# A change to a kernel

A Trainium2 kernel in Tile. Each change is traced through the code before it is run; then its result is given, and at the end why.

## The inputs

From the reference program:

~~~python
D_MODEL = 1024
BATCH = 1
SEQ = 256
DEPTH = 1
CHUNK = 64
Q_BLOCK = 128
EPS = 1e-6
ROPE_THETA = 10000.0
DA_HEADS = 4
DA_HEAD_DIM = 64
DA_V_DIM = 2 * DA_HEAD_DIM
DA_QK_WIDTH = DA_HEADS * 2 * DA_HEAD_DIM
DA_WIDTH = DA_HEADS * DA_V_DIM
HG_HEADS = 4
HG_KEY_DIM = 128
HG_V_DIM = 128
HG_WIDTH = HG_HEADS * HG_KEY_DIM
N_BRANCHES = 2
IN_SPLITS = [DA_QK_WIDTH, DA_QK_WIDTH, DA_WIDTH,
             HG_WIDTH, HG_WIDTH, HG_HEADS * HG_V_DIM, HG_HEADS * HG_V_DIM,
             D_MODEL, D_MODEL]
IN_COLS = sum(IN_SPLITS)
N_EXPERTS = 32
TOP_K = 4
D_EXPERT = D_MODEL
SWIGLU_LIMIT = 7.0
SWIGLU_ALPHA = 1.702
MOE_BLOCK = 256
kernel_name = "hybrid_diffattn_hgrn2_moe_block"
_drawn_inputs = setup_inputs
def setup_inputs(seed: int = 0) -> dict:
    key = jax.random.key(seed)
    ks = jax.random.split(key, 32)
    nrm = lambda k, shape, s: jax.random.normal(k, shape, jnp.float32) * s
    gain = lambda k, shape: 1.0 + 0.05 * jax.random.normal(k, shape, jnp.float32)
    L, D, E = DEPTH, D_MODEL, N_EXPERTS
    return {
        "x": nrm(ks[0], (BATCH, SEQ, D), 1.0),
        "c": nrm(ks[1], (BATCH, D), 1.0),
        "w_mod": nrm(ks[2], (L, D, 6 * D), 0.5 * D ** -0.5),
        "b_mod": nrm(ks[3], (L, 6 * D), 0.02),
        "norm_pre_mix": gain(ks[4], (L, D)),
        "norm_post_mix": gain(ks[5], (L, D)),
        "w_in": nrm(ks[6], (L, D, IN_COLS), D ** -0.5),
        "da_lambda_q1": nrm(ks[7], (L, DA_HEAD_DIM), 0.1),
        "da_lambda_k1": nrm(ks[8], (L, DA_HEAD_DIM), 0.1),
        "da_lambda_q2": nrm(ks[9], (L, DA_HEAD_DIM), 0.1),
        "da_lambda_k2": nrm(ks[10], (L, DA_HEAD_DIM), 0.1),
        "da_subln": gain(ks[11], (L, DA_V_DIM)),
        "hg_lb_logits": nrm(ks[12], (L + 1, HG_WIDTH), 0.1),
        "hg_norm": gain(ks[13], (L, HG_V_DIM)),
        "w_branch_a": nrm(ks[14], (L, DA_WIDTH, D), DA_WIDTH ** -0.5),
        "w_branch_b": nrm(ks[15], (L, HG_HEADS * HG_V_DIM, D), (HG_HEADS * HG_V_DIM) ** -0.5),
        "w_out": nrm(ks[16], (L, D, D), D ** -0.5),
        "norm_pre_ffn": gain(ks[17], (L, D)),
        "norm_post_ffn": gain(ks[18], (L, D)),
        "router_w": nrm(ks[19], (L, D, E), D ** -0.5),
        "router_b": nrm(ks[20], (L, E), 0.01),
        "w_gate_up": nrm(ks[21], (L, E, D, 2 * D_EXPERT), D ** -0.5),
        "b_gate_up": nrm(ks[22], (L, E, 2 * D_EXPERT), 0.02),
        "w_down": nrm(ks[23], (L, E, D_EXPERT, D), D_EXPERT ** -0.5),
        "b_down": nrm(ks[24], (L, E, D), 0.02),
    }
def setup_inputs(seed=0):
    import zlib
    import numpy as np
    out = dict(_drawn_inputs(seed))
    spreads = {}
    factors = {'da_lambda_q1': 2.699,
     'da_lambda_k1': 3.796,
     'da_lambda_q2': 8.0,
     'da_lambda_k2': 7.882,
     'hg_lb_logits': 5.893,
     'norm_post_ffn': 3.997,
     'router_b': 3.634,
     'b_gate_up': 8.0,
     'b_down': 8.0}
    for name, (base, spread) in spreads.items():
        noise = np.random.default_rng([zlib.crc32(name.encode()), seed]).standard_normal(out[name].shape)
        drawn = base * np.exp(spread * noise) if base else spread * noise
        out[name] = __import__('jax').numpy.asarray(drawn.astype(out[name].dtype))
    for name, factor in factors.items():
        out[name] = (out[name] * factor).astype(out[name].dtype)
    return out
~~~

## The kernel

This version passes the check below. Parts that the changes do not touch are left out, as marked.

~~~python
import math
from collections import deque
from contextlib import ExitStack, nullcontext
import numpy as np
import concourse.bass as bass
import concourse.tile as tile
from concourse import mybir
from concourse.masks import make_identity
from concourse._compat import with_exitstack
F32 = mybir.dt.float32
F32R = mybir.dt.float32r
BF16 = mybir.dt.bfloat16
I32 = mybir.dt.int32
AF = mybir.ActivationFunctionType
ALU = mybir.AluOpType
AX = mybir.AxisListType
ET = mybir.EngineType
PSUM = bass.MemoryType.PSUM
P = 128
D = 1024
S = 256
KD = D // P
NT = S // P
NE = 32
TOPK = 4
DFF = 1024
H = 4
EPS = 1e-6
LIMIT = 7.0
# ... lines 30 to 40 stand in the diff
LASTS = 27
NEG = float(np.finfo(np.float32).min)
@with_exitstack
def kernel_body(ctx, tc, a, out):
    nc = tc.nc
    const = ctx.enter_context(tc.tile_pool(name="const", bufs=1, side="left"))
    arena = ctx.enter_context(tc.tile_pool(name="arena", bufs=1, side="left"))
    small = ctx.enter_context(tc.tile_pool(name="small", bufs=4, side="left"))
    lctx = ExitStack()
    late = lctx.enter_context(tc.tile_pool(name="late", bufs=1, side="right"))
    psa = ctx.enter_context(tc.tile_pool(name="psa", bufs=4, space=PSUM))
    psb = ctx.enter_context(tc.tile_pool(name="psb", bufs=2, space=PSUM))
    psc = ctx.enter_context(tc.tile_pool(name="psc", bufs=2, space=PSUM))
    def bank(pool, *shape):
        t = pool.tile([P, 512], F32, name="bank")
        if not shape:
            return t
        if len(shape) == 2:
            return t[:, : shape[0] * shape[1]].rearrange("p (a b) -> p a b", b=shape[1])
        return t[:, : shape[0]]
    piece = lambda i, dt=F32: (arena if i < NA else mo).tile([P, 2048], dt, name="piece", tag=f"ar{i}", bufs=1)
    held = {}
    def ar(i):
        if i not in held:
            held[i] = piece(i)
        return held[i]
    slots = deque()
    def use(*pieces):
        slots.clear()
        slots.extend(pieces)
    def chunk(src, *shape):
        v = part(spot(), 0, *shape)
        nc.sync.dma_start(v, src)
        return v
    def spot():
        slots.rotate(-1)
        return piece(slots[-1])
    def part(t, off, *shape):
        t = ar(t) if isinstance(t, int) else t
        v = t[:, off : off + int(np.prod(shape))]
        if len(shape) == 2:
            return v.rearrange("p (a b) -> p a b", b=shape[1])
        if len(shape) == 3:
            return v.rearrange("p (a b c) -> p a b c", b=shape[1], c=shape[2])
        return v
# ... lines 86 to 92 left out
    def split(v, n, m, order=False):
        hi = late.tile([P, 2048], F32R, name="hi", bufs=3).rearrange("p (a b) -> p a b", b=m)
        (seq if order else now)(A, lambda: nc.scalar.copy(hi, v))
# ... lines 96 to 99 left out
    def split_between(v, m, before):
        hi = late.tile([P, 2048], F32R, name="hi", bufs=3).rearrange("p (a b) -> p a b", b=m)
        lo = piece(parts[0], F32R).rearrange("p (a b) -> p a b", b=m)
        parts.rotate(-1)
        for i in range(2):
            before(i)
            h = slice(2 * i, 2 * i + 2)
            seq(A, lambda: nc.scalar.copy(hi[:, h], v[:, h]))
            seq(V, lambda: nc.vector.tensor_tensor(lo[:, h], v[:, h], hi[:, h].bitcast(F32), ALU.subtract))
        return hi, lo
    def mm3(out, lhs, rhs, start, stop):
        (ah, al), (bh, bl) = lhs, rhs
        nc.tensor.matmul(out, ah, bh, start=start, stop=False, skip_group_check=True)
        nc.tensor.matmul(out, ah, bl, start=False, stop=False, skip_group_check=True)
        return nc.tensor.matmul(out, al, bh, start=False, stop=stop, skip_group_check=True)
    rows = lambda ap, r0, n: ap[r0 : r0 + n * P, :].rearrange("(k p) n -> p k n", p=P)
    as_rows = lambda ap: ap.rearrange("(r q) -> r q", q=P)
    one_row = lambda ap: ap.rearrange("(o q) -> o q", o=1)
    x = const.tile([P, NT, D], F32, name="x")
# ... lines 119 to 124 left out
    vec_rows += [(8 * i, 8 * i + 8, n) for i, n in enumerate(("norm_pre_mix", "norm_pre_ffn", "norm_post_mix", "norm_post_ffn"))]
    def mod_loads(h, between=()):
        ws, between = [], list(between)
        for i in range(KD // 2):
            w = part(piece(slots.popleft()), 0, 2, 2, 512)
            for m in range(2):
                nc.sync.dma_start(w[:, m], rows(a["w_mod"], 2 * P * i, 2)[:, :, 512 * (2 * m + h) : 512 * (2 * m + h + 1)])
# ... lines 132 to 138 left out
    ident = const.tile([P, P], F32, name="ident")
    make_identity(nc, ident)
# ... lines 141 to 145 left out
    nc.gpsimd.affine_select(out=lower, in_=ones, pattern=[[1, P]], compare_op=ALU.is_gt, fill=0.0,
                            base=0, channel_multiplier=-1)
    iota = const.tile([P, S + CA], F32, name="iota")
    nc.gpsimd.iota(iota, pattern=[[1, S + CA]], base=1, channel_multiplier=0, allow_small_or_imprecise_dtypes=True)
    xn2 = const.tile([P, NT, D], F32, name="xn2")
    acc = const.tile([P, NT, D], F32, name="acc")
    gw2 = const.tile([P, KD], F32, name="gw2")
    s2 = late.tile([P, D], F32, name="s2")
    bgu = const.tile([96, 2 * DFF], BF16, name="bgu")
    sel = const.tile([96, NE], BF16, name="sel")
# ... lines 156 to 159 left out
    posm = const.tile([P, NT, NE], F32, name="posm")
    gates = const.tile([P, NT, NE], F32, name="gates")
    counts = const.tile([1, NE + 1], I32, name="counts")
    homes = {"s0": (0, 0), "s1": (0, 1024), "s3": (1, 0), "s7": (1, 1024), "s4": (7, 0), "s8": (7, 1024),
             "s2": (s2, 0), "sx0": (xn2[:, 0], 0), "sx1": (xn2[:, 1], 0), "s5": (acc[:, 0], 0), "s6": (acc[:, 1], 0)}
    home = lambda n, *shape: part(*homes[n], *shape)
    t4 = lambda n: home(n, H, S)
    turn = {}
    def rot(n, *shape):
        t, off, size, bufs = {"t0": (4, 0, 512, 2), "t1": (4, 1024, 512, 2), "t2": (5, 0, 512, 2), "at": (5, 1024, 256, 2)}[n]
        turn[n] = (turn.get(n, -1) + 1) % bufs
        return part(t, off + size * turn[n], *shape)
    def rstd_of(ss, n, dim):
        v = small.tile([P, 8], F32, name="rs_v")[:, :n]
        r = small.tile([P, 8], F32, name="rs_r")[:, :n]
        nc.vector.tensor_scalar(v, ss, 1.0 / dim, EPS, ALU.mult, ALU.add)
        nc.gpsimd.tensor_tensor(r, v, mhalf[:, :n], ALU.pow)
        return r
    def square_mean(junk, v, ms):
        return nc.scalar.activation(junk, v, AF.Square, scale=D**-0.5, accum_out=ms)
    def rstd_of_halves(ms, order=False):
        v = small.tile([P, 1], F32, name="rh_v")
        r = small.tile([P, 1], F32, name="rh_r")
        (seq if order else now)(V, lambda: nc.vector.scalar_tensor_tensor(v, ms[:, 0:1], EPS, ms[:, 1:2], ALU.add, ALU.add))
        nc.gpsimd.tensor_tensor(r, v, mhalf[:, 0:1], ALU.pow)
        return r
    pt = bank(psb, KD)
    nc.tensor.transpose(pt, crow, ident[0:KD, 0:KD])
    csil = late.tile([P, KD], F32, name="csil")
    first = nc.scalar.activation(csil, pt, AF.Sigmoid)
    nc.vector.tensor_tensor(csil, pt, csil, ALU.mult)
    csx = late.tile([P, KD, 32], F32, name="csx")
    nc.vector.tensor_copy(csx, csil.unsqueeze(2).to_broadcast([P, KD, 32]))
    ssx = late.tile([P, NT], F32, name="ssx")
    with tc.issue_after(first.ins):
        for t in range(NT):
            nc.scalar.activation(part(2, t * D, D), x[:, t], AF.Square, accum_out=ssx[:, t : t + 1])
    rx = rstd_of(ssx, NT, D)
# ... lines 198 to 200 left out
    def mod_part(pm, i, w):
        for j in range(4):
            last = nc.tensor.matmul(pm[32 * j : 32 * j + 32], csx[:, 2 * i + j % 2], w[:, j // 2, j % 2], start=i == 0, stop=i == KD // 2 - 1)
        return last
    def mod_half(h, pm):
        m = late.tile([P, 512], F32, name="modrow")
        seq(A, lambda: nc.scalar.copy(m, pm))
        ptm = bank(psb, 4, P)
        for i in range(4):
            seq(T, lambda: nc.tensor.transpose(ptm[:, i], m[:, i * P : (i + 1) * P], ident))
        src = ptm.rearrange("p i (m k r) -> p k m i r", m=2, k=2)[..., 0]
        of_half = lambda v: v.rearrange("p (m k) -> p m k", m=2)[:, :, 4 * h : 4 * h + 4]
        seq(V, lambda: nc.vector.tensor_tensor(of_half(modc[:, 0:16]), src[:, 0], of_half(b_sh1_sc1), ALU.add))
        seq(V, lambda: nc.vector.tensor_tensor(of_half(modc[:, 0:16]), of_half(modc[:, 0:16]), src[:, 1], ALU.add))
        ks = slice(4 * h, 4 * h + 4)
        seq(V, lambda: nc.vector.scalar_tensor_tensor(sa1[:, ks], sc1[:, ks], 1.0, npm[:, ks], ALU.add, ALU.mult))
    def transposed_cols(src, kp, pool):
        ph = bank(pool, 2, S)
        for k in range(2):
            for t in range(NT):
                nc.tensor.transpose(ph[:, k, t * P : (t + 1) * P], src[:, t, (2 * kp + k) * P : (2 * kp + k + 1) * P], ident)
        return ph
    hTh, hTl = (part(piece(i, F32R), 0, KD, S) for i in (14, 15))
    def normed(kp, ph, engine):
        f = late.tile([P, 512], F32, name="f", bufs=2).rearrange("p (k s) -> p k s", k=2)
        for i in range(2):
            ki = slice(2 * kp + i, 2 * kp + i + 1)
            if engine is A:
                seq(A, lambda: nc.scalar.activation(f[:, i], ph[:, i], AF.Identity, bias=sh1[:, ki], scale=sa1[:, ki]))
            else:
                seq(V, lambda: nc.vector.tensor_scalar(f[:, i], ph[:, i], sa1[:, ki], sh1[:, ki], ALU.mult, ALU.add))
        return f
    def normed_split(kp, f):
        ks = slice(2 * kp, 2 * kp + 2)
        seq(A, lambda: nc.scalar.copy(hTh[:, ks], f))
        seq(V, lambda: nc.vector.tensor_tensor(hTl[:, ks], f, hTh[:, ks].bitcast(F32), ALU.subtract))
    def win_chunk(i, kh):
        return chunk(rows(a["w_in"], 512 * kh, 4)[:, :, 512 * i : 512 * (i + 1)], 4, 512)
# ... lines 239 to 242 left out
    def proj(w):
        pp = [bank(psa) for t in range(NT)]
        for kh, (wh, wl) in enumerate(w):
            for t in range(NT):
                ts = slice(t * P, (t + 1) * P)
                for k in range(4):
                    K = 4 * kh + k
                    mm3(pp[t], (hTh[:, K, ts], hTl[:, K, ts]), (wh[:, k], wl[:, k]), K == 0, K == KD - 1)
        return pp
    def proj_T(pp, kh, w, hs=range(H), ks=range(4)):
        wh, wl = w
        for h in hs:
            hs = slice(h * P, (h + 1) * P)
            for k in ks:
                K = 4 * kh + k
                last = mm3(pp[h // 2][:, h % 2], (wh[:, k, hs], wl[:, k, hs]), (hTh[:, K], hTl[:, K]), K == 0 and h % 2 == 0, K == KD - 1)
        return last
    pm = bank(psb)
    for i, w in enumerate(mods[:3]):
        seq(T, lambda: mod_part(pm, i, w))
    pt = bank(psb, P)
    seq(T, lambda: nc.tensor.transpose(pt, vec, ident))
    seq(V, lambda: nc.vector.tensor_copy(cols, pt))
# ... lines 266 to 278 left out
    seq(V, lambda: nc.vector.tensor_tensor(lb, lbe[:, 0], lbe[:, 1], ALU.add))
    seq(V, lambda: nc.vector.reciprocal(lb, lb))
    seq(V, lambda: nc.vector.tensor_tensor(lb, lb, lbe[:, 0], ALU.mult))
    seq(V, lambda: nc.vector.tensor_scalar(olb, lb, -1.0, 1.0, ALU.mult, ALU.add))
    seq(T, lambda: mod_part(pm, 3, mods[3]))
    ph = [transposed_cols(xn2, kp, psc) for kp in (0, 1)]
    mod_half(0, pm)
    f = [normed(kp, ph[kp], V) for kp in (0, 1)]
    pf, pq = ([bank(psa, 2, S) for hp in range(2)] for i in range(2))
    use(8, 9, 10)
    wf = split_between(win_chunk(4, 0), 512, lambda kp: normed_split(kp, f[kp]))
# ... lines 290 to 296 left out
    ph = [transposed_cols(xn2, kp, psc) for kp in (2, 3)]
    pm = bank(psb)
# ... lines 299 to 308 left out
    f = [normed(kp, ph[kp - 2], e) for kp, e in ((2, A), (3, V))]
# ... lines 310 to 312 left out
    for i, n in enumerate(("da_lambda_q1", "da_lambda_q2", "da_lambda_k1", "da_lambda_k2")):
# ... lines 314 to 329 left out
    def vec_sum(c0, rest):
# ... lines 331 to 339 left out
        def last():
            if rest is gate1:
                return gate1(ga)
            pc = bank(psb, KD)
# ... lines 344 to 363 left out
    def gate1(ga):
        for n in range(2):
            ns = slice(512 * n, 512 * (n + 1))
            nc.vector.tensor_tensor(ga[32 * n : 32 * n + 1, ns], ga[32 * n : 32 * n + 1, ns], brow[32 * n : 32 * n + 1], ALU.add)
            pg = bank(psb)
# ... lines 369 to 376 left out
        for _ in range(min(n, len(side))):
            side.popleft()()
    def roped(w, dst):
        pp = proj(w)
        for t in range(NT):
            t1, t2 = rot("t0", 8, 2, 32), rot("t1", 8, 2, 32)
            p4 = pp[t].rearrange("p (g z r) -> p g z r", g=8, z=2)
            cs = rope[:, 0, t].rearrange("p (z r) -> p z r", z=2)
# ... lines 385 to 450 left out
    for t, pp in enumerate(proj(w)):
# ... lines 452 to 481 left out
    for t, pp in enumerate(proj(win(2))):
# ... lines 483 to 485 left out
    for b in range(NT):
# ... lines 487 to 509 left out
        for h in range(H):
            nc.vector.scalar_tensor_tensor(ab[:, h], pb[:, h, 1], cf[:, h : h + 1], pb[:, h, 0], ALU.mult, ALU.add)
        an.append(ab)
        den.append(ri)
    def head_rstd(src):
        sq5 = rot("t1", 512)
        ss = small.tile([P, H], F32, name="ssb")
        nc.scalar.activation(sq5, src.rearrange("p h v -> p (h v)"), AF.Square)
        nc.vector.tensor_reduce(ss, sq5.rearrange("p (h v) -> p h v", h=H), AX.X, ALU.add)
        return rstd_of(ss, H, P)
    sg = home("s2", NT, 512)
    for t, pg in enumerate(proj(win(6))):
        nc.scalar.activation(sg[:, t], pg, AF.Sigmoid)
        nc.vector.tensor_tensor(sg[:, t], pg, sg[:, t], ALU.mult)
    aside(2)
    yb = home("s4", NT, 512)
    for t in range(NT):
        po = bank(psc, H, P)
        for h in range(H):
            hs = slice(h * P, (h + 1) * P)
            nc.tensor.matmul(po[:, h], AT[:, t, h], vi[:, t, hs], start=True, stop=False, skip_group_check=True)
            for n in range(2 * t, 2 * t + 2):
                if n:
                    r0 = (n % 2) * CH
                    nc.tensor.matmul(po[r0 : r0 + CH, h], qt[:, h, n * CH : (n + 1) * CH], St[:, n - 1, h], start=False, stop=True, skip_group_check=True)
        r = head_rstd(po)
        for h in range(H):
            hs = slice(h * P, (h + 1) * P)
            nc.vector.scalar_tensor_tensor(yb[:, t, hs], po[:, h], r[:, h : h + 1], sg[:, t, hs], ALU.mult, ALU.mult)
    siga, sigb = xn2, acc
    def gate(i, dst, n):
        for t, pp in enumerate(proj(win(i))):
            nc.scalar.activation(dst[:, t, 512 * n : 512 * (n + 1)], pp, AF.Sigmoid)
    gate(7, siga, 0)
    aside(3)
    ya = home("s0", NT, 512)
    for b in range(NT):
        po = bank(psc, H, P)
        for h in range(H):
            pat = bank(psb, b + 1, P)
            for s in range(b + 1):
                nc.tensor.transpose(pat[:, s], an[b][:, h, s * P : (s + 1) * P], ident)
            at = rot("at", b + 1, P)
            nc.scalar.copy(at, pat)
            for s in range(b + 1):
                nc.tensor.matmul(po[:, h], at[:, s], va[:, s, h * P : (h + 1) * P], start=s == 0, stop=s == b)
        oo = rot("t0", H, P)
        for h in range(H):
            nc.vector.tensor_scalar(oo[:, h], po[:, h], den[b][:, h, 0:1], None, ALU.mult)
# ... lines 559 to 561 left out
    def transposed_y(src, i, scale):
        dst = piece(i, F32R)
        dh, dl = part(dst, 0, H, S), part(dst, 1024, H, S)
        for t in range(NT):
            ts = slice(t * P, (t + 1) * P)
            pr = bank((psb, psc)[t], H, P)
            for h in range(H):
                nc.tensor.transpose(pr[:, h], src[:, t, h * P : (h + 1) * P], ident)
            f = late.tile([P, 512], F32, name="f", bufs=2).rearrange("p (h s) -> p h s", h=H)
            nc.scalar.activation(f, pr, AF.Copy, scale=scale)
            nc.scalar.copy(dh[:, :, ts], f)
# ... lines 573 to 578 left out
    for i, t in enumerate((3, 5, 2)):
        slots.insert(2 + i, t)
    gate(9, sigb, 0)
    yT.append(transposed_y(ya, 6, subs))
    for i, t in enumerate((4, 0)):
        slots.insert(4 + i, t)
# ... lines 585 to 587 left out
    for n in range(2):
        ns = slice(512 * n, 512 * (n + 1))
        wb, wa = [split(chunk(rows(a[w], 0, 4)[:, :, ns], 4, 512), 4, 512) for w in ("w_branch_b", "w_branch_a")]
        for t in range(NT):
            ts = slice(t * P, (t + 1) * P)
            for (wh, wl), (yh, yl), sig in ((wb, yT[0], sigb), (wa, yT[1], siga)):
                pp = bank(psa)
                for h in range(H):
                    last = mm3(pp, (yh[:, h, ts], yl[:, h, ts]), (wh[:, h], wl[:, h]), h == 0, h == H - 1)
                nc.vector.tensor_tensor(sig[:, t, ns], pp, sig[:, t, ns], ALU.mult)
            nc.vector.tensor_tensor(siga[:, t, ns], siga[:, t, ns], sigb[:, t, ns], ALU.add)
        if n == 0:
            with tc.issue_after(last.ins):
                side.popleft()()
    mg = siga
    slots.insert(2, 1)
    slots.insert(3, 6)
    mTh, mTl = hTh, hTl
    for kp in range(KD // 2):
        ph = transposed_cols(mg, kp, psa)
        ks = slice(2 * kp, 2 * kp + 2)
        nc.scalar.copy(mTh[:, ks], ph)
        nc.vector.tensor_tensor(mTl[:, ks], ph, mTh[:, ks].bitcast(F32), ALU.subtract)
    py = [[bank(psa) for n in range(2)] for t in range(NT)]
    junk = lambda: late.tile([P, 512], BF16, name="junk", bufs=2)
    my = late.tile([P, NT, 2], F32, name="my")
    mx = late.tile([P, NT, 2], F32, name="mx")
    def w_out_half(n):
        ns = slice(512 * n, 512 * (n + 1))
        wo = [split(chunk(rows(a["w_out"], 512 * kh, 4)[:, :, ns], 4, 512), 4, 512) for kh in range(2)]
        def times(t, ks):
            ts = slice(t * P, (t + 1) * P)
            for K in ks:
                wh, wl = wo[K // 4]
                last = mm3(py[t][n], (mTh[:, K, ts], mTl[:, K, ts]), (wh[:, K % 4], wl[:, K % 4]), K == 0, K == KD - 1)
            return last
        return times
    def square(t, n):
        return square_mean(junk(), py[t][n], my[:, t, n : n + 1])
    def gated(t, n):
        return nc.vector.tensor_tensor(py[t][n], py[t][n], gw1[:, 512 * n : 512 * (n + 1)], ALU.mult)
    rwm = late.tile([P, KD, NE], F32, name="rwm")
    lg, top = const.tile([P, NT, NE], F32, name="lg"), const.tile([P, NT, 8], F32, name="top")
    mask = const.tile([P, NT, NE], F32, name="mask")
    hT2 = [acc[:, t].rearrange("p (k s) -> p k s", k=KD) for t in range(NT)]
    def router_weights():
        nc.vector.tensor_tensor(rwm, rw, sa2.unsqueeze(2).to_broadcast([P, KD, NE]), ALU.mult)
        pl = bank(psb, NE)
        for k in range(KD):
            nc.tensor.matmul(pl, sh2[:, k : k + 1].to_broadcast([P, P]), rw[:, k], start=k == 0, stop=k == KD - 1)
        nc.vector.tensor_tensor(rb, pl, rb, ALU.add)
    def residual(t, n, r):
        ns = slice(512 * n, 512 * (n + 1))
        seq(V, lambda: nc.vector.scalar_tensor_tensor(x[:, t, ns], py[t][n], r, x[:, t, ns], ALU.mult, ALU.add))
        seq(A, lambda: square_mean(junk(), x[:, t, ns], mx[:, t, n : n + 1]))
    def rstd(ms):
        r = small.tile([P, 1], F32, name="rh_r")
        v = small.tile([P, 1], F32, name="rh_v")
        seq(V, lambda: nc.vector.scalar_tensor_tensor(v, ms[:, 0:1], EPS, ms[:, 1:2], ALU.add, ALU.add))
        nc.gpsimd.tensor_tensor(r, v, mhalf[:, 0:1], ALU.pow)
        return r
    def transposed_x(t, n):
        ph = bank(psc, 4, P)
        for k in range(4):
            seq(T, lambda: nc.tensor.transpose(ph[:, k], x[:, t, (4 * n + k) * P : (4 * n + k + 1) * P], ident))
        return ph
    def logits(t, between=lambda k: None):
        pl = bank(psb, NE)
# ... lines 656 to 659 left out
    def largest(t, pl, r2):
        seq(V, lambda: nc.vector.scalar_tensor_tensor(lg[:, t], pl, r2, rb, ALU.mult, ALU.add))
        seq(V, lambda: nc.vector.max(top[:, t], lg[:, t]))
        seq(V, lambda: nc.vector.memset(top[:, t, TOPK:8], BIG))
        rep = late.tile([P, NE], F32, name="rep", bufs=2)
        seq(V, lambda: nc.vector.match_replace(rep, top[:, t], lg[:, t], -BIG))
        seq(V, lambda: nc.vector.tensor_tensor(mask[:, t], rep, lg[:, t], ALU.not_equal))
    def slots_of(t):
        pr = bank(psb, NE)
# ... lines 669 to 687 left out
    seq(A, lambda: nc.scalar.copy(hT2[0][:, 0:4], ph[0]))
# ... lines 689 to 699 left out
    seq(A, lambda: nc.scalar.copy(hT2[1][:, 4:8], ph[1]))
    r21 = rstd(mx[:, 1])
    largest(0, pl0, r20)
    for t, r2 in enumerate((r20, r21)):
# ... lines 704 to 706 left out
    put = lambda t, pr: seq(V, lambda: nc.vector.scalar_tensor_tensor(posm[:, t], pr, 1.0, mask[:, t], ALU.add, ALU.mult))
# ... lines 708 to 710 left out
    prc = bank(psb, NE)
    for t in range(NT):
        seq(T, lambda: nc.tensor.matmul(prc, ones, mask[:, t], start=t == 0, stop=t == NT - 1))
    def count():
        seq(V, lambda: nc.vector.tensor_copy(counts[:, 0:NE], prc[0:1]))
        seq(V, lambda: nc.vector.tensor_reduce(counts[:, NE : NE + 1], prc[0:1], AX.X, ALU.max))
    def softmax():
        for t in range(NT):
            nv = small.tile([P, 1], F32, name="nv")
            nc.vector.tensor_scalar(nv, top[:, t, 0:1], -1.0, None, ALU.mult)
            ex = small.tile([P, NE], F32, name="ex", bufs=2)
            nc.scalar.activation(ex, lg[:, t], AF.Exp, bias=nv)
            nc.vector.tensor_tensor(ex, ex, mask[:, t], ALU.mult)
            gs = small.tile([P, 1], F32, name="gs")
            nc.vector.tensor_reduce(gs, ex, AX.X, ALU.add)
            nc.vector.reciprocal(gs, gs)
            nc.vector.tensor_scalar(gates[:, t], ex, gs, None, ALU.mult)
    for i, t in enumerate((14, 15, 11, 12, 13, 7)):
        slots.insert(2 + i, t)
    lctx.close()
    mo = ctx.enter_context(tc.tile_pool(name="mo", bufs=2, side="right", reuse_waits="tile"))
    for i in range(NM):
        slots.insert(8 + i, NA + i)
    nc.gpsimd.memset(acc, 0.0)
    def down_bias():
        p = spot()[0:NE]
        bdn, gT = part(p, 0, D), part(p, D, S)
        nc.sync.dma_start(bdn, a["b_down"])
        def turn():
            pg = bank(psc, S)
            for t in range(NT):
                last = nc.tensor.transpose(pg[0:NE, t * P : (t + 1) * P], gates[:, t], ident)
            nc.scalar.copy(gT, pg[0:NE])
            return last
        def add(t, n):
            ns = slice(512 * n, 512 * (n + 1))
            pc = bank(psc)
            last = nc.tensor.matmul(pc, gT[:, t * P : (t + 1) * P], bdn[:, ns], start=True, stop=True)
            nc.vector.tensor_tensor(acc[:, t, ns], acc[:, t, ns], pc, ALU.add)
            return last
        return [turn] + [lambda t=t, n=n: add(t, n) for t in range(NT) for n in range(2)]
    def slot_is(oh, t, e0, ne, s0, n):
        return nc.vector.tensor_tensor(oh, iota[:, None, s0 : s0 + n].to_broadcast([P, ne, n]),
                                       posm[:, t, e0 : e0 + ne].unsqueeze(2).to_broadcast([P, ne, n]), ALU.is_equal)
    def onehot(e0, ne, s0, n):
        oh = mo.tile([P, NT, EB, CA], F32, name="oh")
        oh = oh.rearrange("p t e c -> p t (e c)")[:, :, : ne * n].rearrange("p t (e c) -> p t e c", c=n)
        for t in range(NT):
            slot_is(oh[:, t], t, e0, ne, s0, n)
        return oh.rearrange("p t e c -> p t (e c)")
    def gathered(ph, xg, kp, cs):
        k = 2 * kp
        nc.scalar.activation(xg[:, k, cs], ph[:, 0], AF.Identity, bias=sh2[:, k : k + 1], scale=sa2[:, k : k + 1])
        nc.vector.tensor_scalar(xg[:, k + 1, cs], ph[:, 1], sa2[:, k + 1 : k + 2], sh2[:, k + 1 : k + 2], ALU.mult, ALU.add)
    def gather(oh, xg, kp, c0=0, c1=None, pool=psc):
        cs = slice(c0, c1 or oh.shape[2])
        ph = bank(pool, 2, cs.stop - c0)
        for j in range(2):
            k = 2 * kp + j
            for t in range(NT):
                last = nc.tensor.matmul(ph[:, j], xn2[:, t, k * P : (k + 1) * P], oh[:, t, cs], start=t == 0, stop=t == NT - 1)
        gathered(ph, xg, kp, cs)
        return last
    def gather_batch(e0):
        xg = mo.tile([P, KD, EB * CA], F32, name="xg")
        oh = onehot(e0, EB, 0, CA)
        return xg, [lambda kp=kp: gather(oh, xg, kp) for kp in range(KD // 2)]
    def swiglu(g, u, s):
        nc.vector.tensor_scalar(g, g, LIMIT, None, ALU.min)
        nc.scalar.activation(s, g, AF.Sigmoid, scale=ALPHA)
        nc.vector.tensor_scalar(u, u, LIMIT, -LIMIT, ALU.min, ALU.max)
        nc.vector.tensor_tensor(s, g, s, ALU.mult)
        nc.vector.scalar_tensor_tensor(s, u, 1.0, s, ALU.add, ALU.mult)
# ... lines 784 to 885 stand in the diff
        for kp in range(KD // 2):
            gather(oh, xr, kp, pool=psb)
        wg = [chunk(rows(a["w_gate_up"][e], P * k, 1), 1, 2 * DFF) for k in range(KD)]
        wd = [chunk(rows(a["w_down"][e], 2 * P * i, 2), 2, D) for i in range(4)]
        p = spot()
        at, gt, s = part(p, 0, 2, 4, P), part(p, 2 * 4 * P, S), part(p, 2 * 4 * P + S, 512)
        for h in range(2):
            for i in range(2):
                ns = slice(1024 * i + 512 * h, 1024 * i + 512 * h + 512)
                nc.tensor.matmul(pp[i], sel[:, e : e + 1].to_broadcast([96, P]), bgu[:, ns], start=True, stop=False)
# ... lines 896 to 905 stand in the diff
        for n in range(2):
            ns = slice(512 * n, 512 * (n + 1))
            py = bank(psb)
            for kk in range(KD):
                nc.tensor.matmul(py, at[:, kk // 4, kk % 4], wd[kk // 2][:, kk % 2, ns], start=kk == 0, stop=kk == KD - 1)
            nc.scalar.copy(s, py)
            for t in range(NT):
                nc.tensor.matmul(fin[t][n], gt[:, t * P : (t + 1) * P], s, start=False, stop=True, skip_group_check=True)
    def rare(fin, spare):
        for _ in range(4):
            slots.pop()
        engines = [ET.PE, ET.Activation, ET.DVE, ET.SP]
        with tc.If(nc.values_load(counts[0:1, NE : NE + 1], engines=engines, min_val=0, max_val=S) > CA):
            for e in range(NE):
                cnt = nc.values_load(counts[0:1, e : e + 1], engines=engines, min_val=0, max_val=S)
                with tc.If(cnt > CA):
                    rest_of(e, CA, fin, spare)
                    with tc.If(cnt > CA + P):
                        rest_of(e, CA + P, fin, spare)
    xg = mo.tile([P, KD, EB * CA], F32, name="xg")
    oh = mo.tile([P, NT, EB, CA], F32, name="oh")
    for t in range(NT):
        seq(V, lambda: slot_is(oh[:, t], t, 0, EB, 0, CA))
    count()
    oh = oh.rearrange("p t e c -> p t (e c)")
    ph = [bank((psc, psb)[kp % 2], 2, CA) for kp in range(KD // 2)]
    for t in range(NT):
        for k in range(KD):
            seq(T, lambda: nc.tensor.matmul(ph[k // 2][:, k % 2], xn2[:, t, k * P : (k + 1) * P], oh[:, t, 0:CA], start=t == k % 2 == 0,
                                            stop=t == NT - 1, skip_group_check=True))
    for kp in range(KD // 2):
# ... lines 937 to 997 stand in the diff
        for n in range(2):
            square_mean(sq, fin[t][n], ss[:, n : n + 1])
            seq(V, lambda: nc.vector.tensor_tensor(acc[:, t, 512 * n : 512 * (n + 1)], fin[t][n], w2[:, n], ALU.mult))
            yield
        yield rstd_of_halves(ss, True)
    def finish(t, n, r):
        ns = slice(512 * n, 512 * (n + 1))
        seq(V, lambda: nc.vector.scalar_tensor_tensor(x[:, t, ns], acc[:, t, ns], r, x[:, t, ns], ALU.mult, ALU.add))
        nc.sync.dma_start(out[t * P : (t + 1) * P, ns], x[:, t, ns])
    m0, m1 = mean(0), mean(1)
    next(m0), next(m0)
    r0 = next(m0)
    next(m1)
    finish(0, 0, r0)
    next(m1)
    r1 = next(m1)
    finish(0, 1, r0)
    finish(1, 0, r1)
    finish(1, 1, r1)
def _rope_tables():
    pos = np.arange(S, dtype=np.float32)
    inv = np.float32(10000.0) ** (-np.arange(0, 64, 2, dtype=np.float32) / np.float32(64))
    ang = (pos[:, None] * inv[None, :].astype(np.float32)).astype(np.float32)
    cos, sin = np.cos(ang).astype(np.float32), np.sin(ang).astype(np.float32)
    return np.concatenate([cos, cos], axis=1), np.concatenate([-sin, sin], axis=1)
_SHAPES = {
    "x": (S, D), "c": (D,), "w_mod": (D, 6 * D), "b_mod": (6 * D,), "norm_pre_mix": (D,), "norm_post_mix": (D,),
    "w_in": (D, 5632), "da_lambda_q1": (64,), "da_lambda_k1": (64,), "da_lambda_q2": (64,), "da_lambda_k2": (64,),
    "da_subln": (128,), "hg_lb_logits": (D,), "hg_norm": (128,), "w_branch_a": (512, D), "w_branch_b": (512, D),
    "w_out": (D, D), "norm_pre_ffn": (D,), "norm_post_ffn": (D,), "router_w": (D, NE), "router_b": (NE,),
    "w_gate_up": (NE, D, 2 * DFF), "b_gate_up": (NE, 2 * DFF), "w_down": (NE, DFF, D), "b_down": (NE, D),
}
def kernel(**inputs):
    import concourse.bacc as _bacc
    import concourse.tile as _tile
    from concourse.bass_utils import run_bass_kernel_spmd as _run
    nc = _bacc.Bacc("TRN2", target_bir_lowering=False, num_devices=1)
    arrays, args = {}, {}
    host = {n: np.ascontiguousarray(inputs[n]).reshape(s) for n, s in _SHAPES.items()}
    host["rope_cos"], host["rope_sin"] = _rope_tables()
# ... lines 1038 to 1040 left out
    out = nc.dram_tensor("out_0_dram", (S, D), F32, kind="ExternalOutput").ap()
# ... lines 1042 to 1044 left out
    return r.results[0]["out_0_dram"].reshape(1, S, D)
~~~

## The check

Each version is built for the chip and then run in the instruction-level simulator with its race detector on. The run must end, and the outputs must be finite and agree with the reference within bounds. A version can fail by a data race, a semaphore race, a deadlock, NaN or inf, wrong values, a read of memory that it has not written, or a refusal by the build. The simulator fills memory that was never written with NaN and refuses most reads of bytes that still belong to an earlier tile. Tile gives a tile its slot at its first write; tiles of one tag take their slots in the order in which the code first writes them, while other ready work may be reordered; a deadlock over slots is found when the kernel is built.

## Change 1, to the kernel above

~~~diff
--- before.py
+++ after.py
@@ -30,11 +30,10 @@
 ALPHA = 1.702
 LAMBDA_INIT = 0.8 - 0.6 * math.exp(0.0)
 CH = 64
+C = 64
+CA = 96
 U = 32
-CA = 96
-KI = (4, 8)
 EB = 2
-GB = 4
 BIG = 3.0e38
 NA = 16
 NM = 2
@@ -784,102 +783,84 @@
         return s
     quarter = lambda v, q: v.rearrange("p (h q c) -> p h q c", h=2, q=4)[:, :, q]
     halves = lambda v: v.rearrange("p (h c) -> p h c", h=2)
-    def gate_up(e, xg, wg, cnt):
-        pp = [bank(psa) for _ in range(CA // U)]
-        def bias(u):
+    def bias(e, out, m, of):
+        nc.tensor.matmul(out, sel[:, e : e + 1].to_broadcast([96, m]), of, start=True, stop=False, skip_group_check=True)
+    def gate_up_64(e, pg, pu, xg, wg, ks):
+        places = [(pg, 0), (pg, C), (pu, 0), (pu, C)]
+        if ks[0] == 0:
+            for q, (pp, r) in enumerate(places):
+                bias(e, pp[r : r + C], C, bgu[:, 512 * q : 512 * (q + 1)])
+        for k in ks:
+            for q, (pp, r) in enumerate(places):
+                nc.tensor.matmul(pp[r : r + C], xg[:, k, :C], wg[k][:, 0, 512 * q : 512 * (q + 1)],
+                                 start=False, stop=k == KD - 1, skip_group_check=True)
+    def gate_up_32(e, po, xg, wg, ks, s0):
+        if ks[0] == 0:
             for q in range(4):
-                nc.tensor.matmul(halves(pp[u][U * q : U * q + U]), sel[:, e : e + 1].to_broadcast([96, U]), quarter(bgu, q),
-                                 start=True, stop=False, skip_group_check=True)
-        def some(u, ks):
-            for k in ks:
-                for q in range(4):
-                    last = nc.tensor.matmul(halves(pp[u][U * q : U * q + U]), xg[:, k, U * u : U * u + U], quarter(wg[k][:, 0], q),
-                                            start=False, stop=k == KD - 1, skip_group_check=True)
-            return last
-        bias(0)
-        ki = KI[e > 0]
-        for kp in range(KD // ki):
-            ks = range(ki * kp, ki * kp + ki)
-            last = some(0, ks)
-            with tc.If(cnt > U):
-                if kp == 0:
-                    bias(1)
-                some(1, ks)
-                with tc.If(cnt > 2 * U):
-                    if kp == 0:
-                        bias(2)
-                    some(2, ks)
-        return pp
+                bias(e, halves(po[U * q : U * q + U]), U, quarter(bgu, q))
+        for k in ks:
+            for q in range(4):
+                nc.tensor.matmul(halves(po[U * q : U * q + U]), xg[:, k, s0 : s0 + U], quarter(wg[k][:, 0], q),
+                                 start=False, stop=k == KD - 1, skip_group_check=True)
     def transposed(act, at, n, pt=None):
-        pt = bank(psb, n, P) if pt is None else pt[:, : n * P].rearrange("p (a b) -> p a b", b=P)
+        pt = bank(psb, n, P) if pt is None else pt
         for j in range(n):
-            last = nc.tensor.transpose(pt[:, j], act[:, j * P : (j + 1) * P], ident)
-        nc.scalar.copy(at, pt)
-        return last
-    def down(at, wd):
-        py = bank(psb)
+            nc.tensor.transpose(pt[:, j], act[:, j * P : (j + 1) * P], ident)
+        for h in range(2):
+            (nc.vector.tensor_copy if h else nc.scalar.copy)(at[:, h * n // 2 : (h + 1) * n // 2], pt[:, h * n // 2 : (h + 1) * n // 2])
+    def down_64(at, wd, py):
+        for kk in range(KD):
+            half, j = divmod(kk, 4)
+            for n in range(2):
+                nc.tensor.matmul(py[C * n : C * n + C], at[:, j, C * half : C * half + C], wd[kk // 2][:, kk % 2, 512 * n : 512 * (n + 1)],
+                                 start=kk == 0, stop=kk == KD - 1, skip_group_check=True)
+    def down_32(at, wd, py):
         for kk in range(KD):
             q, j = divmod(kk, 2)
             for c in range(4):
                 nc.tensor.matmul(py[U * c : U * c + U, 0:256], at[:, j, U * q : U * q + U], wd[kk // 2][:, kk % 2, 256 * c : 256 * (c + 1)],
                                  start=kk == 0, stop=kk == KD - 1, skip_group_check=True)
-        return py
-    def placed(py, y, r):
-        for c in range(4):
-            dst, src = y[U * r : U * r + U, 256 * c : 256 * (c + 1)], py[U * c : U * c + U, 0:256]
-            nc.vector.tensor_copy(dst, src) if c % 2 else nc.scalar.copy(dst, src)
     def weigh(gd, i, t, s0):
         nc.vector.tensor_scalar(gd, iota[:, None, s0 : s0 + gd.shape[2]].to_broadcast(list(gd.shape)), posm[:, t, i : i + 1], gates[:, t, i : i + 1],
                                 ALU.is_equal, ALU.mult)
-    def weighted_group(e, gt):
-        gd = mo.tile([P, NT, GB, U], F32, name="gd", bufs=1)
+    def weights(e, gd, s0, n):
         for t in range(NT):
-            slot_is(gd[:, t], t, e, GB, 0, U)
-            nc.vector.tensor_tensor(gd[:, t], gd[:, t], gates[:, t, e : e + GB].unsqueeze(2).to_broadcast([P, GB, U]), ALU.mult)
-        def turn():
-            pt = bank(psc, NT, P)
+            weigh(gd[:, t].rearrange("p (z c) -> p z c", c=n), e, t, s0)
+    def turned(gd, gt, pt):
+        for t in range(NT):
+            nc.tensor.transpose(pt[:, t * P : (t + 1) * P], gd[:, t], ident)
+        nc.scalar.copy(gt, pt[:, :S])
+    def combine(gt, y, n):
+        for c in range(4):
+            pc = bank((psc, psb)[c // 2], NT, 256)
+            cs = slice(256 * c, 256 * (c + 1))
+            if n == U:
+                rs, src = slice(U * c, U * c + U), y[U * c : U * c + U, 0:256]
+            else:
+                h = c // 2
+                rs, src = slice(C * h, C * h + C), y[C * h : C * h + C, 256 * (c % 2) : 256 * (c % 2) + 256]
             for t in range(NT):
-                last = nc.tensor.transpose(pt[:, t], gd[:, t].rearrange("p z c -> p (z c)"), ident)
-            nc.scalar.copy(gt, pt.rearrange("p t s -> p (t s)"))
-            return last
-        return turn
-    def combine_group(gt, y):
-        def part(t, n):
-            ns = slice(512 * n, 512 * (n + 1))
-            pc = bank(psc)
-            last = nc.tensor.matmul(pc, gt[:, t * P : (t + 1) * P], y[:, ns], start=True, stop=True)
-            nc.vector.tensor_tensor(acc[:, t, ns], acc[:, t, ns], pc, ALU.add)
-            return last
-        return [lambda t=t, n=n: part(t, n) for t in range(NT) for n in range(2)]
-    def more_sum(gto, py):
-        yo = mo.tile([P, 256], F32, name="yo", tag="gdo", bufs=1)
-        nc.scalar.copy(yo, py[:, 0:256])
-        for c in range(4):
-            pc = bank((psc, psb)[c % 2], NT, 256)
-            for t in range(NT):
-                nc.tensor.matmul(pc[:, t], gto[32 * c : 32 * c + 32, t * P : (t + 1) * P], yo[32 * c : 32 * c + 32], start=True, stop=True)
-            cs = slice(256 * c, 256 * (c + 1))
+                nc.tensor.matmul(pc[:, t], gt[rs, t * P : (t + 1) * P], src, start=True, stop=True)
             nc.vector.tensor_tensor(acc[:, :, cs], acc[:, :, cs], pc, ALU.add)
-    def more_sum_into(fin, gto, py):
-        yo = mo.tile([P, KD, EB * CA], F32, name="xg").rearrange("p k c -> p (k c)")[:, :D]
-        nc.vector.memset(yo, 0.0)
-        for c in range(4):
-            nc.scalar.copy(yo[32 * c : 32 * c + 32, 256 * c : 256 * (c + 1)], py[32 * c : 32 * c + 32, 0:256])
+    def combine_into(fin, gt, y, n):
         for t in range(NT):
-            for n in range(2):
-                nc.tensor.matmul(fin[t][n], gto[:, t * P : (t + 1) * P], yo[:, 512 * n : 512 * (n + 1)], start=False, stop=True,
-                                 skip_group_check=True)
-    def more(e, u, so, wd, fin=None, pt=None):
-        ato, gto = mo.tile([P, 2, P], F32, name="ato", bufs=1), mo.tile([P, S], F32, name="gto", bufs=1)
-        transposed(so, ato, 2)
-        gdo = mo.tile([P, NT, 4, U], F32, name="gdo", bufs=1)
-        pt = bank(psc, S) if pt is None else pt[:, :S]
-        for t in range(NT):
-            weigh(gdo[:, t], e, t, U * u)
-            nc.tensor.transpose(pt[:, t * P : (t + 1) * P], gdo[:, t].rearrange("p z c -> p (z c)"), ident)
-        nc.scalar.copy(gto, pt)
-        py = down(ato, wd)
-        more_sum(gto, py) if fin is None else more_sum_into(fin, gto, py)
+            for h in range(2):
+                if n == C:
+                    nc.tensor.matmul(fin[t][h], gt[C * h : C * h + C, t * P : (t + 1) * P], y[C * h : C * h + C], start=False, stop=True,
+                                     skip_group_check=True)
+                else:
+                    for c in (2 * h, 2 * h + 1):
+                        cs = slice(256 * (c % 2), 256 * (c % 2) + 256)
+                        nc.tensor.matmul(fin[t][h][:, cs], gt[U * c : U * c + U, t * P : (t + 1) * P], y[U * c : U * c + U, 0:256],
+                                         start=False, stop=True, skip_group_check=True)
+    def out_of(at, wd, n, y, gd, gt, fin, pt):
+        py = bank(psb)
+        turned(gd, gt, bank(psc) if pt is None else pt)
+        (down_64 if n == C else down_32)(at, wd, py)
+        w = 512 if n == C else 256
+        nc.scalar.copy(y[:, : w // 2], py[:, : w // 2])
+        nc.vector.tensor_copy(y[:, w // 2 : w], py[:, w // 2 : w])
+        combine(gt, y, n) if fin is None else combine_into(fin, gt, y, n)
     def rest_of(e, s0, fin, pp):
         xr = mo.tile([P, KD, EB * CA], F32, name="xg")
         oh = onehot(e, 1, s0, P)
@@ -896,10 +877,10 @@
                 for k in range(KD):
                     nc.tensor.matmul(pp[i], xr[:, k, :P], wg[k][:, 0, ns], start=False, stop=k == KD - 1)
             transposed(swiglu(*pp, s), at[:, h], 4)
-        gd = mo.tile([P, NT, GB, U], F32, name="gd", bufs=1)
+        gd = mo.tile([P, NT, 3, C], F32, name="gd", bufs=1)
         pt = bank(psb, S)
         for t in range(NT):
-            gv = gd[:, t].rearrange("p z c -> p (z c)")
+            gv = gd[:, t, 0:2].rearrange("p z c -> p (z c)")
             weigh(gv.unsqueeze(1), e, t, s0)
             nc.tensor.transpose(pt[:, t * P : (t + 1) * P], gv, ident)
         nc.scalar.copy(gt, pt)
@@ -937,61 +918,69 @@
         gathered(ph[kp], xg, kp, slice(0, CA))
     first = [lambda kp=kp: gather(oh, xg, kp, CA) for kp in range(KD // 2)]
     softmax()
-    pend = None
+    load = lambda e: nc.values_load(counts[0:1, e : e + 1], engines=[ET.PE, ET.Activation, ET.DVE], min_val=0, max_val=S)
+    fin = pt = None
     for e in range(NE):
-        r = e % GB
-        cnt = nc.values_load(counts[0:1, e : e + 1], engines=[ET.PE, ET.Activation, ET.DVE], min_val=0, max_val=S)
+        j = e % EB
+        cnt = load(e)
         wg = [chunk(rows(a["w_gate_up"][e], P * k, 1), 1, 2 * DFF) for k in range(KD)]
         if e == LASTS:
             w2 = part(piece(slots.popleft()), 0, 2, 512)
             for n, pr in enumerate(rows_of(gw2, psc)):
                 nc.scalar.copy(w2[:, n], pr)
-        pp = gate_up(e, xg[:, :, e % EB * CA : (e % EB + 1) * CA], wg, cnt)
-        act = swiglu(pp[0][:, 0:256], pp[0][:, 256:512], mo.tile([P, 256], F32, name="s", bufs=1))
-        fill = []
-        if r == 0:
-            fill = combine_group(*pend) if pend is not None else []
-            gt = mo.tile([P, S], F32, name="gt", bufs=1)
-            fill.insert(2, weighted_group(e, gt))
-            y = mo.tile([P, D], F32, name="y", bufs=1)
-        if e == 0:
-            fill += first
-        if e % EB == 0:
+        if j == 0:
             xgn, todo = gather_batch(e + EB) if e + EB < NE else (None, [])
-            fill += todo[:1]
+            fill = (first if e == 0 else []) + todo[:2]
         elif e < NE - 1:
-            fill += todo[1:] + (down_bias() if e == LASTS else [])
+            fill = todo[2:] + (down_bias() if e == LASTS else [])
         else:
             fin = [[bank(psc), bank(psc)], [bank(psa), bank(psa)]]
             def before(t, n):
                 return nc.tensor.matmul(fin[t][n], ident, acc[:, t, 512 * n : 512 * (n + 1)], start=True, stop=False, skip_group_check=True)
             fill = [lambda t=t, n=n: before(t, n) for t in range(NT) for n in range(2)]
-        at = mo.tile([P, 2, P], F32, name="actT", bufs=1)
-        so = mo.tile([P, 2, 256], F32, name="so", bufs=1)
-        wd = [chunk(rows(a["w_down"][e], 2 * P * i, 2), 2, D) for i in range(4)]
+        xe = xg[:, :, j * CA : (j + 1) * CA]
+        pg, pu = bank(psa), bank(psa)
+        act = mo.tile([P, 512], F32, name="s", bufs=1)
+        so = mo.tile([P, 256], F32, name="so", bufs=1)
+        gd = mo.tile([P, NT, P], F32, name="gd", bufs=1)
+        gdo = mo.tile([P, NT, P], F32, name="gdo", bufs=1)
+        po = bank(psa) if e < NE - 1 else pu
+        for ks in (range(4), range(4, KD)):
+            with tc.If(cnt > U) as many:
+                gate_up_64(e, pg, pu, xe, wg, ks)
+                with tc.If(cnt > C):
+                    gate_up_32(e, po, xe, wg, ks, C)
+                if ks[0]:
+                    swiglu(pg, pu, act)
+                    weights(e, gd, 0, C)
+                    with tc.If(cnt > C):
+                        swiglu(po[:, :256], po[:, 256:], so)
+                        weights(e, gdo, C, U)
+            with many.Else():
+                gate_up_32(e, pg, xe, wg, ks, 0)
+                if ks[0]:
+                    swiglu(pg[:, :256], pg[:, 256:], act[:, :256])
+                    weights(e, gd, 0, U)
         for g in fill:
             g()
-        transposed(act, at, 2)
-        with tc.If(cnt > U):
-            swiglu(pp[1][:, 0:256], pp[1][:, 256:512], so[:, 0])
-            with tc.If(cnt > 2 * U):
-                swiglu(pp[2][:, 0:256], pp[2][:, 256:512], so[:, 1])
+        wd = [chunk(rows(a["w_down"][e], 2 * P * i, 2), 2, D) for i in range(4)]
         if e == NE - 1:
             spare = [bank(psa), bank(psa)]
             rare(fin, spare)
-        placed(down(at, wd), y, r)
-        with tc.If(cnt > U):
-            ends = (fin, spare[0]) if e == NE - 1 else ()
-            more(e, 1, so[:, 0], wd, *ends)
-            with tc.If(cnt > 2 * U):
-                more(e, 2, so[:, 1], wd, *ends)
-        if e % EB == EB - 1:
+            pt = spare[0]
+        at = mo.tile([P, 4, P], F32, name="actT", bufs=1)
+        y, gt = mo.tile([P, 512], F32, name="y", bufs=1), mo.tile([P, S], F32, name="gt", bufs=1)
+        with tc.If(cnt > U) as many:
+            transposed(act, at, 4)
+            out_of(at, wd, C, y, gd, gt, fin, pt)
+            with tc.If(cnt > C):
+                transposed(so, at[:, 0:2], 2)
+                out_of(at[:, 0:2], wd, U, y, gdo, gt, fin, pt)
+        with many.Else():
+            transposed(act[:, :256], at[:, 0:2], 2)
+            out_of(at[:, 0:2], wd, U, y, gd, gt, fin, pt)
+        if j == EB - 1:
             xg = xgn
-        if r == GB - 1:
-            pend = (gt, y)
-    for t in range(NT):
-        for n in range(2):
-            nc.tensor.matmul(fin[t][n], gt[:, t * P : (t + 1) * P], y[:, 512 * n : 512 * (n + 1)], start=False, stop=True, skip_group_check=True)
     def mean(t):
         sq = mo.tile([P, 512], BF16, name="fsq", tag="oh")
         ss = small.tile([P, 2], F32, name="fss")
~~~

### Trace

1. The hunks in order.
- Constants: `C = 64` is added; `KI` and `GB` go; `CA` stays 96.
- `gate_up` becomes `gate_up_64` (two psa banks, 64-partition outputs) and `gate_up_32` (one bank, 32-partition outputs).
- `transposed` copies in two halves, one on ScalarE and one on VectorE.
- `down` becomes `down_64` and `down_32`.
- The grouped weighting and combining become a per-expert `weights`, `turned`, `combine`, `combine_into` and `out_of`.
- `rest_of`: the tile `gd` takes shape `[P, NT, 3, C]`, with z 0 and 1 used.
- Main loop: two `If(cnt > U)`/`Else` pairs over `ks`, then `fill`, `wd` and (for e=31) `rare`, then an `If`/`Else` with `out_of`. Tags s, so, gd, gdo, actT, y and gt all have bufs=1. The final K=128 combine after the loop is removed.

2. Layout of the 64 path. `places = [(pg, 0), (pg, C), (pu, 0), (pu, C)]` puts gate columns 0..511 on pg rows 0..63, gate columns 512..1023 on pg rows 64..127, and the up columns likewise on pu. After `swiglu(pg, pu, act)` and four transposes, `at[p, j, 64*half + c]` holds feature 512*half + 128*j + p. `down_64` with kk=0 reads half 0, j 0; kk=5 reads half 1, j 1, feature block 640..767; kk=7 reads 896..1023. `wd[kk // 2][:, kk % 2]` is that same block, so this closes.

3. Layout of the 32 path. `quarter` gives gate columns 256q..256q+255 on rows 32q. kk=3 gives q=1, j=1, features 384..511, which is w_down block 3. `xg[:, k, s0 : s0 + U]` with s0=64 reads columns 64..95 of a 96-wide view, inside CA.

4. Accumulate flags. The Trainium skill's page on PSUM says `first_mm` clears the bank's bits only on the quadrants written. The biases on rows 0..63 and 64..127 of pg touch separate quadrants, and so do `py[C * n : C * n + C]` in `down_64`. In `combine`, pc[:, 0] is finished before pc[:, 1] starts, and the clear leaves data alone. No loss there.

5. Is everything that is read written? With c=64, `weights` fills z=2 blocks of 64, with c=32 z=4 blocks of 32; both cover all 128 columns of `gd[:, t]`. `act[:, :256]` is written in the Else and only that part is read in the later Else. `y` is copied for w=512 or 256 columns, and `combine` reads exactly those. The two `If(cnt > U)` tests use the same register value, so the branches agree.

6. Operand legality. The Ifs contain only TensorE, ScalarE and VectorE work, the three engines for which `load` fetches cnt. Each VectorE instruction in `swiglu` has one PSUM tensor input. Row slices start at 0, 32, 64 or 96. The named scratch tags without xg and oh go from 3328 to 2688 floats per partition, so space shrinks.

7. Lookahead for e=0. `first` completes xg columns 96..191 within e=0's fill, before e=1 reads them. `todo[:2]` runs at e=0 and `todo[2:]` at e=1, before `xg = xgn`. At e=30 `todo` is empty and at e=31 fill holds the four `before` calls. This closes.

8. At e=31, `po = bank(psa) if e < NE - 1 else pu`. Does the third tier overwrite the second? With cnt > 64, `gate_up_32(e, po, ...)` issues `start=True` biases onto pu between the two halves of `gate_up_64`, whose up sums live there. The up values would be destroyed. This needs the count of expert 31 above 64; the average is 256*4/32 = 32, so it is a value fault on unlikely data.

9. `combine_into` with n == U writes `fin[t][h][:, cs]` from row slices 32c. For h=0, c=0 uses row tile 0 and c=1 row tile 32, into one bank with no wait between. The PSUM page says that two TensorE writes from different row tiles of one tiling mode into one bank × quadrant collide, and column separation does not help. The removed `more_sum_into` used zero-padded K=128 operands instead. This is met when expert 31 has at most 32 or more than 64 tokens. With n == C the two row tiles go to separate banks.

10. PSUM slots at e=31. psc: fin[0] takes both banks, and `turned` uses `pt = spare[0]` instead of psc. psa: pg and pu are released after `swiglu`, so fin[1] plus spare make four. psb carries the transposes, py and the banks of `rest_of` in turn. No cycle here.

11. SBUF tags at e=31. Which tiles are live while `rare` is emitted? `gd = mo.tile([P, NT, P], F32, name="gd", bufs=1)` is first written by `weights(e, gd, 0, C)` or `weights(e, gd, 0, U)` in the ks=4..7 pass, before `rare(fin, spare)`. Its last read is `nc.tensor.transpose(pt[:, t * P : (t + 1) * P], gd[:, t], ident)` in `turned`, called from `out_of` after `rare`. So gd holds the only slot of tag "gd" throughout `rare`.

12. Does `rare` need that slot? `rest_of` has `gd = mo.tile([P, NT, 3, C], F32, name="gd", bufs=1)` and first writes it through `weigh(gv.unsqueeze(1), e, t, s0)`. The pool is `mo`, the default tag is the name, and bufs is 1: the same slot. The runtime test on counts does not matter, since both Ifs are scheduled at build, and `for e in range(NE)` emits 32 × 2 such tiles.

13. Could `out_of` be scheduled ahead to free the slot? It writes `spare[0]`, given as `pt`, which `rest_of` writes first as `pp[0]` inside `rare`, so `turned` has to follow those writes. The If of `rare` is one unit in the schedule. Thus the inner gd waits for the release of the outer gd, the release waits for `turned`, and `turned` waits for `rare`. The cycle is closed on every schedule.

14. Did the earlier order avoid this? The earlier gd came from `weighted_group` at e=28 and was consumed by `turn` in that same expert's fill, so the slot was free at e=31. The other tags `rest_of` takes are xg and oh with two bufs. The e=31 xg has had its last read in the gate-up Ifs before `rare`, so only gd is caught.

15. Weighing. The gd cycle is independent of data and is met while building. The row-tile collision in step 9 and the pu overwrite in step 8 depend on expert 31's count and need a built kernel. The forecast is a deadlock over the single gd slot, reported at build.

Verdict before the run: it deadlocks (chance of passing: 5 in 100).

### Result

The version deadlocked.

~~~text
DeadlockException: Deadlock detected!
Tile gd_13721 (needed by I-13589, BassTileConditionalBlock from kernel.py::899) is waiting for a slot of tag 'gd' (without tag= or offset=, a tile's tag is its name) of pool 'mo' (bufs=1); all of that tag's slots are held by gd_13426.
If the tiles on a line above must be live at the same time, raise bufs= for their tag or give some of them another tag.
  line 1031, in kernel: with _tile.TileContext(nc) as tc:
~~~

## Trying a fix

Steps 11 to 13 found this cycle: gd_13426 is expert 31's outer `gd`, gd_13721 is likely the first inner one in the conditional block I-13589 of `rare`. The inner tile needs its own tag; `gdo` is no substitute, because that tag is also held until `out_of`.

~~~diff
--- before.py
+++ after.py
@@ -878,5 +878,5 @@
                     nc.tensor.matmul(pp[i], xr[:, k, :P], wg[k][:, 0, ns], start=False, stop=k == KD - 1)
             transposed(swiglu(*pp, s), at[:, h], 4)
-        gd = mo.tile([P, NT, 3, C], F32, name="gd", bufs=1)
+        gd = mo.tile([P, NT, 3, C], F32, name="gd", tag="gdr", bufs=1)
         pt = bank(psb, S)
         for t in range(NT):
~~~

Tag `gdr` is used only in `rest_of`, where each tile is read by its transposes before the next is written, so the cycle is gone. The scratch tags grow from 2688 to 2944 floats per partition, below the earlier 3328. The faults of steps 8 and 9 remain possible: a count above 64 for expert 31 is unlikely, but one of at most 32 is common, and the race detector may object to its row tiles. Chance of passing: 70 in 100.

The patched version failed with a data race.

~~~text
PsumBankConflict: PSUM bank conflict (core 0): PE WRITE(bank_13418) and the earlier PE WRITE(bank_13418) both use PSUM bank 7, partitions 0-31, and nothing orders them: the earlier instruction is PE instruction #4136 and engine PE is only synchronized with PE instructions through #4135. PSUM collision: two Tensor Engine matmuls from different row tiles (stationary operands at SBUF partitions 0 and 32, tiling mode 32x128) write the same PSUM bank quadrant (partitions 0-127 and 0-127) without ordering. The PE array runs different row tiles of one tiling mode concurrently; on trn2 this is NRT error 1004 (PSUM_COLLISION) at 4 or more fp32 columns per matmul and silently wrong sums at 1-2 columns. Order the two with a semaphore wait, or put them on different banks. (neuron-cc's scheduler fences such pairs, in a pass concourse does not run; Tile serializes the accesses to each PSUM bank.)
[cut]
~~~

### A second try, on top of the first

The first fault is gone: the build got through, and the collision of step 9 that it hid now shows. The message names two PE writes to bank_13418, the later one being unordered after the earlier, #4136, with stationary operands at partitions 0 and 32. In `combine_into` with `n == U`, c=0 and c=1 send `gt[U * c : U * c + U, ...]` into the two column halves of one `fin[t][0]`; c=2 and c=3, at partitions 64 and 96, do so in `fin[t][1]`. The `n == C` branch and `combine` keep one row tile per bank. A single K=128 product on a zero-padded copy of `y`, as in the removed `more_sum_into`, supplies the order and needs no new tag. On the same third tier, `po` must also leave `pu`, whose sums step 8 shows being overwritten.

~~~diff
--- before.py
+++ after.py
@@ -844,4 +844,9 @@
             nc.vector.tensor_tensor(acc[:, :, cs], acc[:, :, cs], pc, ALU.add)
     def combine_into(fin, gt, y, n):
+        if n == U:
+            yo = mo.tile([P, KD, EB * CA], F32, name="xg").rearrange("p k c -> p (k c)")[:, :D]
+            nc.vector.memset(yo, 0.0)
+            for c in range(4):
+                nc.scalar.copy(yo[U * c : U * c + U, 256 * c : 256 * (c + 1)], y[U * c : U * c + U, 0:256])
         for t in range(NT):
             for h in range(2):
@@ -850,8 +855,6 @@
                                      skip_group_check=True)
                 else:
-                    for c in (2 * h, 2 * h + 1):
-                        cs = slice(256 * (c % 2), 256 * (c % 2) + 256)
-                        nc.tensor.matmul(fin[t][h][:, cs], gt[U * c : U * c + U, t * P : (t + 1) * P], y[U * c : U * c + U, 0:256],
-                                         start=False, stop=True, skip_group_check=True)
+                    nc.tensor.matmul(fin[t][h], gt[:, t * P : (t + 1) * P], yo[:, 512 * h : 512 * (h + 1)], start=False, stop=True,
+                                     skip_group_check=True)
     def out_of(at, wd, n, y, gd, gt, fin, pt):
         py = bank(psb)
@@ -945,5 +948,5 @@
         gd = mo.tile([P, NT, P], F32, name="gd", bufs=1)
         gdo = mo.tile([P, NT, P], F32, name="gdo", bufs=1)
-        po = bank(psa) if e < NE - 1 else pu
+        po = bank(psa)
         for ks in (range(4), range(4, KD)):
             with tc.If(cnt > U) as many:
~~~

All four row blocks of `gt` hold the same weights, so the padded K=128 product gives the same sums, with one full-height operand per bank. `yo` takes an `xg` slot after the last `xg` and `xr` reads. The separate `po` is released by its `swiglu` before the spares need their slots: `fin[1]` and `spare` make four psa banks. What remains is a chance of slot trouble in the branches or another hidden fault. Chance of passing: 83 in 100.

The patched version passed the check.

The run confirms that the padded product removes the collision and that the build finds slots for `yo`; the patched version was not run on a chip. The product does not order the two row tiles, as "supplies the order" suggests: it replaces them by one product that spans all rows. For expert 31 the patch cures the fault and keeps the 64-row path. It gives up the direct 32-row products there, adding a memset and four ScalarE copies. The `po` hunk was not tested alone, and no printed result shows a count above 64, so it is not proven.

## Why change 1 failed

The deciding rule for the deadlock is Tile's: a slot is given at first write, in written order within a tag. Before the change, `gd` came from `weighted_group` at e=28 and its `turn` ran in that expert's fill, so the slot was free when `rare` came.

The second fault rests on the Trainium skill's page on PSUM: two TensorE writes from different row tiles of one tiling mode into one bank and quadrant collide, also when their columns are disjoint. The PE array may run such tiles concurrently, and Tile adds nothing beyond queue order between two TensorE accesses to one bank of one tile. Before the change, `more_sum_into` used K=128 operands padded with zeros.

On a chip. The build stops while the instructions are being ordered, so no program exists and nothing reaches a chip.

The trace in hindsight. The forecast was right. Steps 11 to 13 decided it: the held slot, the second `gd` inside `rare`, and the return edge through `spare[0]`. Recounted: 3328 against 2688 floats, 32 × 2 = 64 inner tiles, mean load 32. Step 14's list of the other tags is incomplete: `rest_of` also takes `ar` pieces with `bufs=1` through `chunk` and `spot`. Its finding still holds, since `rare` first pops the four pieces that hold `wd` from `slots`.

Once the cycle was gone, the first try's run met step 9's collision, so expert 31 did reach an `n == U` product on the check's data. Step 8's overwrite of `pu` above 64 tokens was never shown by a run. The patched version closes it by giving `po` its own bank; how unlikely such a count is remains a guess about the router.

To carry over. When a `bufs=1` tile's first write is moved ahead of a conditional block and its last read stays behind it, look inside that block, helpers included, for another tile of the same tag or default name, even on a path that seldom runs. A deadlock at build hides faults of the run: mend those that the trace has found as well.
